# A change to a kernel

A Trainium2 kernel in Tile. Each change is traced through the code before it is run; then its result is given, and at the end why.

## The inputs

From the reference program:

~~~python
D_MODEL = 1024
BATCH = 1
SEQ = 128
DEPTH = 2
DEC_BATCH = 1
DEC_SEQ = 512
PAST_LEN = 256
GRID_W = 64
HEAD_DIM = 64
N_Q_HEADS = 8
N_KV_HEADS = 2
GQA_GROUP = N_Q_HEADS // N_KV_HEADS
ATTN_W = N_Q_HEADS * HEAD_DIM
KV_W = N_KV_HEADS * HEAD_DIM
ROPE_AXIS_PAIRS = HEAD_DIM // 4
ROPE_THETA = 10000.0
Q_BLOCK = 128
SSM_W = D_MODEL // 2
SSM_GROUP = 16
N_SSM_GROUPS = SSM_W // SSM_GROUP
STATE_P = 64
DT_MIN = 1e-3
DT_MAX = 1e-1
FOURIER_W = D_MODEL // 2
FOURIER_GROUPS = 4
FOURIER_GW = FOURIER_W // FOURIER_GROUPS
N_BRANCH = 3
D_IN = ATTN_W + 2 * KV_W + SSM_W + FOURIER_W + N_BRANCH * D_MODEL
SPLITS = [ATTN_W, ATTN_W + KV_W, ATTN_W + 2 * KV_W, ATTN_W + 2 * KV_W + SSM_W,
          ATTN_W + 2 * KV_W + SSM_W + FOURIER_W]
D_FF = ((8 * D_MODEL // 3 + 127) // 128) * 128
CONV_W = 3
EPS = 1e-6
ALPHA = (2 * DEPTH) ** 0.25
BETA = (8 * DEPTH) ** -0.25
kernel_name = "hybrid_diffusion_prefix_trunk_step"
~~~

The reference program's inputs, by name, type and shape:

~~~text
x_prompt: float32 [1, 128, 1024]
x_sample: float32 [1, 512, 1024]
c: float32 [1, 1024]
cache_k: float32 [1, 2, 256, 2, 64]
cache_v: float32 [1, 2, 256, 2, 64]
state_ssm: float32 [1, 2, 2, 32, 64, 2]
c_ctx: float32 [1024]
w_ada: float32 [2, 1024, 6144]
b_ada: float32 [2, 6144]
w_in: float32 [2, 1024, 4864]
q_norm_g: float32 [2, 64]
k_norm_g: float32 [2, 64]
ssm_a_re: float32 [2, 2, 32, 64]
ssm_a_im: float32 [2, 2, 32, 64]
ssm_log_dt: float32 [2, 2, 32]
ssm_b_re: float32 [2, 2, 32, 64, 16]
ssm_b_im: float32 [2, 2, 32, 64, 16]
ssm_c_re: float32 [2, 2, 32, 16, 64]
ssm_c_im: float32 [2, 2, 32, 16, 64]
ssm_d: float32 [2, 512]
w_glu: float32 [2, 512, 512]
b_glu: float32 [2, 512]
w_br_attn: float32 [2, 512, 1024]
w_br_ssm: float32 [2, 512, 1024]
w_br_four: float32 [2, 512, 1024]
w_out: float32 [2, 1024, 1024]
ln1_g: float32 [2, 1024]
ln1_b: float32 [2, 1024]
w_up: float32 [2, 1024, 5632]
conv_w: float32 [2, 3, 5632]
conv_b: float32 [2, 5632]
w_down: float32 [2, 2816, 1024]
ln2_g: float32 [2, 1024]
ln2_b: float32 [2, 1024]
~~~

## The kernel

This version passes the check below. Parts that the changes do not touch are left out, as marked.

~~~python
import math
from contextlib import ExitStack
import numpy as np
import concourse.bass as bass
import concourse.tile as tile
from concourse import mybir
from concourse._compat import with_exitstack
F32 = mybir.dt.float32
F32R = mybir.dt.float32r
I32 = mybir.dt.int32
AF = mybir.ActivationFunctionType
OP = mybir.AluOpType
AX = mybir.AxisListType
PSUM = bass.MemoryType.PSUM
DRAM = bass.MemoryType.DRAM
P = 128
NL = 2
D = 1024
KT = 8
NTOK = 640
HW = (256, 384)
HS = (slice(0, 256), slice(256, 640))
HB = (0, 256, 640)
NPR = 128
NFF = 22
ALPHA = (2 * NL) ** 0.25
EPS = 1e-6
SEG = {0: [(0, 128, 0), (128, 256, 1)], 1: [(0, 384, 1)]}
NCH = 80
VP = 65
class Trunk:
    def __init__(self, ctx, tc, ins, outs):
        self.ctx, self.tc, self.nc = ctx, tc, tc.nc
        self.i, self.o = ins, outs
        tp = tc.tile_pool
        self.const = ctx.enter_context(tp(name="const", bufs=1))
        self.wp = ctx.enter_context(tp(name="wp", bufs=1))
        self.main = ctx.enter_context(tp(name="main", bufs=1))
        self.small = ctx.enter_context(tp(name="small", bufs=1))
# ... lines 40 to 54 stand in the diff
        self.mmx = n
        def off():
            self.mmx = 0
        st.callback(off)
        return st
    def ld(self, dst, src):
        return self.nc.sync.dma_start(dst, src)
    def split(self, h, l, src):
        nc = self.nc
        nc.scalar.copy(h, src)
        nc.vector.tensor_tensor(l, src, h.bitcast(F32), OP.subtract)
    def wunit(self, src, n=1024):
        raw = self.wp.tile([P, 1024], F32, name="wraw", tag="wraw", bufs=3)
        self.ld(raw[:, :n], src)
        h = self.wp.tile([P, 1024], F32R, name="wh", tag="wh", bufs=4)
        l = self.wp.tile([P, 1024], F32R, name="wl", tag="wl", bufs=4)
        self.split(h[:, :n], l[:, :n], raw[:, :n])
        return h, l
    def mm3(self, ps, pairs):
        mm = self.nc.tensor.matmul
        n = len(pairs)
        for j, (wh, wl, xh, xl) in enumerate(pairs):
# ... lines 77 to 79 left out
    def stream(self, tiles, operand, consume, lag):
        loaded = {}
        n = len(tiles)
        def go(j, half):
            key, src, width, offs = tiles[j]
            if src not in loaded:
                loaded[src] = self.wunit(self.usrc(src), width)
            h, l = loaded[src]
            pairs = []
# ... lines 89 to 100 stand in the diff
        name, idx = src
        ap = self.i[name]
# ... lines 103 to 109 stand in the diff
        nc.vector.tensor_scalar(out.bitcast(I32), a.bitcast(I32), -1.0, float(0x5F3759DF), op0=OP.mult, op1=OP.add)
        nc.vector.tensor_scalar(a, v, -0.5, None, op0=OP.mult)
        for _ in range(iters):
            nc.vector.tensor_tensor(b, out, out, OP.mult)
            nc.vector.tensor_tensor(b, b, a, OP.mult)
            nc.vector.scalar_tensor_tensor(out, b, 1.5, out, OP.add, OP.mult)
    def constants(self):
        nc, c = self.nc, self.const
        self.ident = c.tile([P, P], F32, name="ident")
        self.ld(self.ident, self.i["ident"])
        self.ones = c.tile([P, P], F32, name="ones")
        nc.vector.memset(self.ones, 1.0 / D)
        self.x0 = None
    def silu_c(self):
        nc, s = self.nc, self.small
        cv = s.tile([P, KT, 2], F32, name="cv")
        self.ld(cv, self.i["cvec"])
        t = s.tile([P, KT, 2], F32, name="cvt")
        nc.scalar.activation(t, cv, AF.Tanh, scale=0.5)
# ... lines 129 to 133 left out
        for l in range(NL):
            self.mod.append(s.tile([P, 6, KT, 2], F32, name=f"mod{l}"))
            b = s.tile([P, 6, KT], F32, name=f"bada{l}")
            self.ld(b, self.i["b_ada"][l])
            self.bada.append(b)
        self.adar = s.tile([P, 256], F32, name="adar")
# ... lines 140 to 155 stand in the diff
        src = pt[:, :256].rearrange("p (h j q) -> p h j q", h=2, j=4)
# ... lines 157 to 162 stand in the diff
        return t
    def derive_u(self, l):
        nc, s, m = self.nc, self.small, self.mod[l]
        sc = s.tile([P, KT, 2], F32, name=f"su{l}")
# ... lines 167 to 189 left out
    def modsplit(self, src, half, sc, sh, dt, uh, ul):
        nc = self.nc
        t = self.main.tile([P, 384], F32, name="ut", tag="ut", bufs=2)[:, :HW[half]]
        for a, b, v in SEG[half]:
            nc.scalar.activation(uh[:, dt, a:b], src[:, a:b], AF.Identity, bias=sh[:, dt, v:v + 1], scale=sc[:, dt, v:v + 1])
            nc.vector.tensor_scalar(t[:, a:b], src[:, a:b], sc[:, dt, v:v + 1], sh[:, dt, v:v + 1], op0=OP.mult, op1=OP.add)
        nc.vector.tensor_tensor(ul[:, dt], t, uh[:, dt].bitcast(F32), OP.subtract)
    def utiles(self):
        t = {}
        for half in range(2):
# ... lines 200 to 243 stand in the diff
        s = self.small
        p = self.prep
# ... lines 246 to 248 left out
        with tc.tile_pool(name="zoh", bufs=1, side="right") as z:
# ... lines 250 to 351 left out
    def ssm_prep(self, l):
# ... lines 353 to 357 left out
        gl = slice(l * 32, (l + 1) * 32)
        with tc.tile_pool(name=f"prep{l}", bufs=1, side="right") as z, tc.tile_pool(name=f"prps{l}", bufs=1, space=PSUM, side="right") as zp:
            raw = {}
            for n in ("b_re", "b_im", "c_re", "c_im"):
                raw[n] = z.tile([P, 32, 16], F32, name=n)
                self.ld(raw[n], self.i[n][l])
            br, bi, cr, ci = (raw[n] for n in ("b_re", "b_im", "c_re", "c_im"))
# ... lines 365 to 376 left out
            t1 = z.tile([P, 32, 16], F32, name="pt1")
            f = [self.fzero[:, ri, gl].unsqueeze(2).broadcast_to((P, 32, 16)) for ri in range(2)]
            for ri, (x, y, op) in enumerate(((br, bi, OP.subtract), (bi, br, OP.add))):
                V.tensor_tensor(t1, f[0], x, OP.mult)
                V.tensor_tensor(bb[:, ri, :32], f[1], y, OP.mult)
                V.tensor_tensor(bb[:, ri, :32], t1, bb[:, ri, :32], op)
            for d in range(2):
                r = slice(64 * d, 64 * d + 64)
# ... lines 385 to 391 stand in the diff
                def lb(tab):
                    return tab[:, gg].unsqueeze(3).broadcast_to(shp)
                def nb(x):
                    return x[:, gs].unsqueeze(2).broadcast_to(shp)
                def prod(tab, out, ri, a, b, op):
                    ta = z.tile([P, 4, 8, 16], F32, name="pa", tag="pa", bufs=2)
# ... lines 398 to 407 left out
                for hh in range(2):
                    pt = zp.tile([P, 512], F32, name="ptp", tag="ptp", bufs=2)
# ... lines 410 to 438 left out
        for ch in range(8):
# ... lines 440 to 452 left out
        gl = slice(l * 32, (l + 1) * 32)
# ... lines 454 to 466 left out
    def ssm_out(self, l, z, zp, V, U, yd):
        nc = self.nc
        fw, bw = slice(0, 64), slice(64, 128)
        for hf in range(2):
            Y = z.tile([P, 16, NCH], F32, name="Yh", tag="Yh", bufs=1)
            for c4 in range(4):
# ... lines 473 to 485 left out
                for t in range(8):
                    src = pd[g0:g0 + 4, :, (7 - t) * 16:(7 - t) * 16 + P].rearrange("g n q -> n g q")
# ... lines 488 to 504 left out
    def layer(self, l):
        nc, tc = self.nc, self.tc
        st = ExitStack()
        u = self.u
        i = self.i
        sd = self.dram.tile([512, 8, NCH], F32, name=f"sd{l}")
        yd = self.dram.tile([512, 8, NCH], F32, name=f"yd{l}")
        td = self.dram.tile([24, P, NTOK], F32, name=f"td{l}")
        def uop(half, kt, key):
            return u[half, "h"][:, kt], u[half, "l"][:, kt]
# ... lines 515 to 520 stand in the diff
        sre = {}
        def take_s(ct, half, ps):
            if half == 0:
                sre[ct] = z.tile([P, 8, NCH], F32, name="sre", tag="sre", bufs=2)
            nc.scalar.copy(sre[ct][:, :, HB[half] // 8:HB[half + 1] // 8], ps.rearrange("p (c t) -> p t c", t=8))
            if half == 1:
                self.ld(sd[ct * P:(ct + 1) * P], sre[ct])
        self.stream([wz(j) for j in range(4)], uop, take_s, 1)
        U = z.tile([P, 32, NCH], F32, name="U")
        for t in range(8):
            self.ld(U[t * 16:(t + 1) * 16], sd[:, t, :].rearrange("(g n) c -> n g c", n=16))
        X = self.main.tile([P, 5248], F32, name="Vst", tag="X", bufs=1)
        V = X.rearrange("p (s q) -> p s q", q=64)
# ... lines 534 to 566 stand in the diff
            src = yb[:, ct, :, HB[half] // 8:HB[half + 1] // 8].rearrange("p t c -> p c t")
            t3 = t.rearrange("p (c t) -> p c t", t=8)
            nc.vector.scalar_tensor_tensor(t3, t3, 1.0, src, OP.add, OP.mult)
            nc.scalar.activation(sh[half][:, ct], t, AF.Copy, scale=0.25)
            nc.vector.scalar_tensor_tensor(sl[half][:, ct], t, 0.25, sh[half][:, ct].bitcast(F32), OP.mult, OP.subtract)
        self.stream([(ct, ("w_glu", (l, ct // 2)), 1024, [(ct % 2) * 512 + kt * P for kt in range(4)]) for ct in range(4)],
                    lambda half, kt, key: (gh[half][:, kt], glo[half][:, kt]), take_glu, 1)
        s1.close()
        m = {}
        def branch(bi, first, last, operand, mh=None):
# ... lines 577 to 583 stand in the diff
                if first:
                    nc.vector.scalar_tensor_tensor(acc, t, 1.0, ps, OP.add, OP.mult)
# ... lines 586 to 588 left out
                if last:
                    self.split(mh[half, "h"][:, dt], mh[half, "l"][:, dt], acc)
            self.stream([(dt, ("w_br", (l, bi, dt // 2)), 1024, [(dt % 2) * 512 + kt * P for kt in range(4)]) for dt in range(8)],
                        operand, take, 1)
# ... lines 593 to 606 stand in the diff
        self.ln[l] = self.lnp(l)
        g1, g2, a2, c2 = self.derive(l)
        r = self.main.tile([P, 5248], F32, name="rt", tag="X", bufs=1)
        rh = [r[:, KT * HB[h]:KT * HB[h + 1]].rearrange("p (k t) -> p k t", k=KT) for h in range(2)]
# ... lines 611 to 617 stand in the diff
                x = rh[half][:, dt, a:b]
                nc.vector.scalar_tensor_tensor(x, ps[:, a:b], g[:, dt, v:v + 1], x, OP.mult, OP.add)
        def take_out(dt, half, ps):
            resid(dt, half, ps, g1)
            self.ln_add(lst, half, rh[half], dt)
            if dt == KT - 1:
                if not u2:
                    u2.update(self.utiles())
                self.ln_finish(lst[half], rh[half], half, a2, c2, self.ln[l][:, 0], self.ln[l][:, 1], u2)
        self.stream([(dt, ("w_out", (l, dt)), 1024, [kt * P for kt in range(8)]) for dt in range(8)],
                    lambda half, kt, key: (mh[half, "h"][:, kt], mh[half, "l"][:, kt]), take_out, 2)
# ... lines 629 to 637 stand in the diff
            nc.gpsimd.tensor_scalar(r[:, dt], r[:, dt], g[:, dt:dt + 1], b[:, dt:dt + 1], op0=OP.mult, op1=OP.add)
        if out is not None:
            self.ld(out[:, :, HS[half]], r)
    def fourier(self, l, uop, wz, fh, fl):
        nc, tc = self.nc, self.tc
        with tc.tile_pool(name=f"fou{l}", bufs=1, side="right") as z, tc.tile_pool(name=f"foup{l}", bufs=1, space=PSUM, side="right") as zp:
            fT = z.tile([P, 4, NTOK], F32, name="fT")
            def take_f(j, half, ps):
                nc.scalar.copy(fT[:, j - 4, HS[half]], ps)
            self.stream([wz(4 + j) for j in range(4)], uop, take_f, 1)
            cd = z.tile([P, 256], F32, name="cd")
            self.ld(cd, self.i["dft_c"])
            lp = z.tile([P, 2, P], F32, name="lp")
            self.ld(lp, self.i["dft_p"])
            ls = z.tile([P, 4, 2, 258], F32, name="ls")
            self.ld(ls, self.i["dft_s"])
            for g in range(4):
                ab = z.tile([P, 5, 256], F32, name="ab", tag="ab", bufs=2)
                for tt in range(5):
                    ps = zp.tile([P, 512], F32, name="psa", tag="psa", bufs=3)
                    nc.tensor.matmul(ps[:, :256], fT[:, g, tt * P:(tt + 1) * P], cd, start=True, stop=True)
                    nc.scalar.copy(ab[:, tt], ps[:, :256])
                f = z.tile([P, NTOK], F32, name="fo", tag="fo", bufs=2)
                ps = zp.tile([P, 512], F32, name="psp", tag="psa", bufs=3)
                for q in range(2):
                    nc.tensor.matmul(ps[:, :P], ab[:, 0, q * P:(q + 1) * P], lp[:, q], start=q == 0, stop=q == 1)
                nc.scalar.copy(f[:, :P], ps[:, :P])
                pq = []
                for q in range(2):
                    ps = zp.tile([P, 512], F32, name="psq", tag="psa", bufs=3)
                    for kt in range(4):
                        nc.tensor.matmul(ps[:, :258], ab[:, 1 + kt, q * P:(q + 1) * P], ls[:, kt, q], start=kt == 0, stop=kt == 3)
                    pq.append(ps)
                qs = z.tile([P, 258], F32, name="qs", tag="qs", bufs=2)
                nc.scalar.copy(qs, pq[1][:, :258])
                nc.vector.tensor_tensor(f[:, P:P + 257], pq[0][:, :257], qs[:, :257], OP.add)
# ... lines 674 to 680 stand in the diff
        def lhs(tt, n, kt):
# ... lines 682 to 804 stand in the diff
        nb = 1 if nk == 1 else 2
        S = zp.tile([P, 2, 512], F32, name="S", tag="S", bufs=2)
        for b in range(nb):
            k0 = 0 if nk == 1 else P + b * 384
            for hl in range(2):
                nc.tensor.matmul(S[:, b, :w], q, kt[:, hl, k0:k0 + w], start=hl == 0, stop=hl == 1)
        sv = S[:, :nb, :w]
        st = z.tile([P, 4], F32, name="st", tag="st", bufs=4)
        nc.vector.tensor_reduce(st[:, 0:1], sv, AX.XY, OP.max)
        nc.vector.tensor_scalar(st[:, 1:2], st[:, 0:1], -0.125, None, op0=OP.mult)
        p = z.tile([P, 768], F32, name="prob", tag="prob", bufs=2)
        pv = p[:, :nb * w].rearrange("p (b w) -> p b w", b=nb)
        nc.scalar.activation(pv, sv, AF.Exp, bias=st[:, 1:2], scale=0.125, accum_out=st[:, 2:3])
        nc.vector.reciprocal(st[:, 3:4], st[:, 2:3])
# ... lines 819 to 825 stand in the diff
    def ffn(self, l, u2, rh, resid, g2):
        nc, tc = self.nc, self.tc
# ... lines 828 to 837 stand in the diff
                pst, act = {}, {}
                def take_up(j, half, ps):
# ... lines 840 to 842 left out
                    A, B = pst.pop((j, 0)), pst.pop((j, 1))
# ... lines 844 to 896 left out
        return ap
    def run(self, layers=NL):
# ... lines 899 to 926 stand in the diff
@with_exitstack
def trunk_kernel(ctx, tc, ins, outs, layers=NL):
    Trunk(ctx, tc, ins, outs).run(layers)
OUTS = {
    "y": (P, KT, NTOK),
    "k": (NL, P, P),
# ... lines 933 to 935 left out
def _layout(a):
    f = np.float32
    A = {k: np.asarray(v) for k, v in a.items()}
# ... lines 939 to 945 left out
    def units(w, n):
# ... lines 947 to 961 left out
    t1 = np.repeat(c, 2, axis=1)
    t2 = np.stack([-s, s], -1).reshape(n, 64)
    r["rope"] = np.stack([t1, t2], 0).reshape(2, 4, P, 64).transpose(2, 0, 1, 3).astype(f)
    for nm, src in (("ck", "cache_k"), ("cv", "cache_v")):
# ... lines 966 to 971 left out
    for nm in ("b_re", "b_im"):
        r[nm] = A["ssm_" + nm].transpose(0, 1, 3, 2, 4).reshape(NL, P, 32, 16)
    for nm in ("c_re", "c_im"):
# ... lines 975 to 991 left out
    cv = np.concatenate([A["conv_w"], A["conv_b"][:, None]], 1).reshape(NL, 4, 2, NFF, P)
# ... lines 993 to 1003 left out
def _collect(res):
    y = res["y"].transpose(1, 0, 2).reshape(D, NTOK).T
    yp = np.ascontiguousarray(y[:NPR])[None]
# ... lines 1007 to 1011 left out
def kernel(**inputs):
    import concourse.bacc as _bacc
    import concourse.tile as _tile
# ... lines 1015 to 1017 left out
    for name, a in _layout(inputs).items():
        arrays[f"in_{name}_dram"] = a
# ... lines 1020 to 1026 stand in the diff
~~~

## The check

Each version is built for the chip and then run in the instruction-level simulator with its race detector on. The run must end, and the outputs must be finite and agree with the reference within bounds. A version can fail by a data race, a semaphore race, a deadlock, NaN or inf, wrong values, a read of memory that it has not written, or a refusal by the build. The simulator fills memory that was never written with NaN and refuses most reads of bytes that still belong to an earlier tile. Tile gives a tile its slot at its first write; tiles of one tag take their slots in the order in which the code first writes them, while other ready work may be reordered; a deadlock over slots is found when the kernel is built. The race detector takes semaphore waits and drains, with what follows from them, as order. Queue order serves between TensorE's matmuls and transposes, except in the row-tile case below; on another engine it does not order a compute instruction's write after an earlier compute instruction's read, whatever the distance. It also counts as data races, when nothing orders them, two engines on one PSUM bank and 32-partition quadrant, reads included; two matmuls from different row tiles of one tiling mode into one bank and quadrant; and two Pool instructions in which different Q7 cores both read or both write the same 16 partitions, the cores being counted from each operand's start partition. A wait on an engine's compute instruction covers its earlier compute instructions. Most reads of SBUF or PSUM bytes last written under another tensor's name are refused, padding included.

## Change 1, to the kernel above

~~~diff
--- before.py
+++ after.py
@@ -40,15 +40,12 @@
         self.ps = ctx.enter_context(tp(name="ps", bufs=1, space=PSUM))
         self.dram = ctx.enter_context(tp(name="scr", bufs=1, space=DRAM))
         self.engs = [self.nc.vector, self.nc.gpsimd]
-    def psum(self, tag, shape=(P, 512), pool=None, bufs=None):
-        b = {"sd": 1}.get(tag, bufs)
-        return (pool or self.ps).tile(list(shape), F32, name="ps_" + tag, tag=tag, bufs=b)
-    def mmbank(self):
+    def mmbank(self, nm):
         k = self.mmi % (2 + self.mmx)
         self.mmi += 1
         if k < 2:
-            return self.ps.tile([P, 512], F32, name="ps_mm", tag="mm", bufs=2)
-        return self.mmpool.tile([P, 512], F32, name="ps_mx", tag="mx", bufs=self.mmx)
+            return self.ps.tile([P, 512], F32, name="mm_" + nm, tag="mm", bufs=2)
+        return self.mmpool.tile([P, 512], F32, name="mm_" + nm, tag="mx", bufs=self.mmx)
     def mmextra(self, n):
         st = ExitStack()
         self.mmpool = st.enter_context(self.tc.tile_pool(name=f"mmx{self.mmi}", bufs=1, space=PSUM))
@@ -89,12 +86,13 @@
             for kt, o in enumerate(offs):
                 xh, xl = operand(half, kt, key)
                 pairs.append((h[:, o:o + P], l[:, o:o + P], xh, xl))
-            ps = self.mmbank()
+            ps = self.mmbank(src[0])
             self.mm3(ps[:, :HW[half]], pairs)
             consume(key, half, ps[:, :HW[half]])
         for j in range(n + lag):
             if j < n:
                 go(j, 0)
+            self.fill()
             if j >= lag:
                 go(j - lag, 1)
     def usrc(self, src):
@@ -103,7 +101,7 @@
         for k in idx:
             ap = ap[k]
         return ap
-    def rsqrt(self, out, v, tmp, shape_n, iters=3):
+    def rsqrt(self, out, v, tmp, iters=3):
         nc = self.nc
         a, b = tmp
         nc.vector.tensor_scalar(a.bitcast(I32), v.bitcast(I32), 1, None, op0=OP.logical_shift_right)
@@ -140,16 +138,17 @@
         nc.vector.memset(self.adar, 0.0)
     def ada(self, l, vec):
         nc = self.nc
-        ps = self.psum("sd")
+        ps = self.adp.tile([P, 512], F32, name="adps", tag="ad", bufs=1)
         for kt in range(KT):
             raw = self.wp.tile([P, 1024], F32, name="araw", tag="wraw", bufs=3)
             self.ld(raw, self.i["w_ada"][l][vec][kt])
             for j in range(4):
                 nc.tensor.matmul(ps[32 * j:32 * j + 2, :256], self.cs[:, kt, :], raw[:, 256 * j:256 * (j + 1)],
                                  start=kt == 0, stop=kt == KT - 1, tile_position=(0, 32 * j))
+            yield
         for j in range(4):
             nc.scalar.copy(self.adar[32 * j:32 * j + 2, :], ps[32 * j:32 * j + 2, :256])
-        pt = self.psum("sd")
+        pt = self.adp.tile([P, 512], F32, name="adpt", tag="ad", bufs=1)
         for h in range(2):
             nc.tensor.transpose(pt[:, h * P:(h + 1) * P], self.adar[:, h * P:(h + 1) * P], self.ident)
         m = self.mod[l][:, vec]
@@ -157,6 +156,19 @@
         for v in range(2):
             nc.vector.tensor_tensor(m[:, :, v].rearrange("p (j h) -> p h j", h=2), src[:, :, :, v],
                                     self.bada[l][:, vec].rearrange("p (j h) -> p h j", h=2), OP.add)
+        yield
+    def fill(self, n=1):
+        while n and self.fillers:
+            if next(self.fillers[0], "end") == "end":
+                self.fillers.pop(0)
+            else:
+                n -= 1
+    def adpool(self, names):
+        st = ExitStack()
+        self.adp = st.enter_context(self.tc.tile_pool(name=f"adp{self.mmi}", bufs=1, space=PSUM))
+        self.fillers = [self.ada(l, v) for l, v in names]
+        st.callback(lambda: self.fill(1 << 30))
+        return st
     def lnp(self, l):
         t = self.small.tile([P, 4, KT], F32, name=f"lnp{l}")
         self.ld(t, self.i["lnp"][l])
@@ -200,44 +212,53 @@
             for n in ("h", "l"):
                 t[half, n] = self.main.tile([P, KT, HW[half]], F32R, name=f"u{n}{half}", tag=f"U{half}", bufs=2)
         return t
-    def ln_begin(self):
-        return {}
+    def shift(self, r):
+        nc = self.nc
+        n = r.shape[2]
+        s = self.main.tile([P, 384], F32, name="shs", tag="lns", bufs=4)[:, :n]
+        nc.gpsimd.tensor_tensor(s, r[:, 0], r[:, 1], OP.add)
+        for dt in range(2, KT):
+            nc.gpsimd.tensor_tensor(s, s, r[:, dt], OP.add)
+        ps = self.mmbank("shift")
+        nc.tensor.matmul(ps[:, :n], self.ones, s, start=True, stop=True)
+        for dt in range(KT):
+            nc.vector.tensor_tensor(r[:, dt], r[:, dt], ps[:, :n], OP.subtract)
     def ln_add(self, st, half, r, dt):
         nc = self.nc
-        if dt == 1:
-            s = st[half] = self.main.tile([P, 384], F32, name="lns", tag="lns", bufs=2)[:, :HW[half]]
-            nc.vector.tensor_tensor(s, r[:, 0], r[:, 1], OP.add)
-        elif dt > 1:
-            s = st[half]
-            nc.vector.tensor_tensor(s, s, r[:, dt], OP.add)
-    def ln_half(self, st, r):
+        n = HW[half]
+        sq = self.main.tile([P, 384], F32, name="lnsq", tag="lnsq", bufs=2)[:, :n]
+        eng = nc.gpsimd if dt < 6 else nc.vector
+        if dt == 0:
+            st[half] = [self.main.tile([P, 384], F32, name=f"ln{x}", tag="lns", bufs=4)[:, :n] for x in "sq"]
+            s, q = st[half]
+            nc.scalar.activation(q, r[:, 0], AF.Square)
+            return
+        s, q = st[half]
+        nc.scalar.activation(sq, r[:, dt], AF.Square)
+        eng.tensor_tensor(s, r[:, 0] if dt == 1 else s, r[:, dt], OP.add)
+        eng.tensor_tensor(q, q, sq, OP.add)
+    def ln_half(self, st, n):
         nc, m = self.nc, self.main
-        nt = r.shape[2] // P
-        n = nt * P
-        ps = self.psum("sd")
-        nc.tensor.matmul(ps[:, :n], self.ones, st, start=True, stop=True)
-        q = m.tile([P, 384], F32, name="lnq", tag="lns", bufs=2)[:, :n]
-        for dt in range(KT):
-            nc.vector.tensor_tensor(r[:, dt], r[:, dt], ps[:, :n], OP.subtract)
-            sq = m.tile([P, 384], F32, name="lnsq", tag="lnsq", bufs=2)[:, :n]
-            nc.scalar.activation(sq, r[:, dt], AF.Square)
-            if dt == 0:
-                q0 = sq
-            elif dt == 1:
-                nc.vector.tensor_tensor(q, q0, sq, OP.add)
-            else:
-                nc.vector.tensor_tensor(q, q, sq, OP.add)
-        pv = self.psum("sd")
-        for j in range(nt):
-            nc.tensor.matmul(pv[:, j:j + 1], q[:, j * P:(j + 1) * P], self.ones[:, 0:1], start=True, stop=True)
-        w = m.tile([P, 4, 4], F32, name="lnw", tag="lnw", bufs=2)
-        v, rs, t1, t2 = (w[:, k, :nt] for k in range(4))
-        nc.vector.tensor_scalar(v, pv[:, :nt], EPS / ALPHA ** 2, None, op0=OP.add)
-        self.rsqrt(rs, v, (t1, t2), 3)
-        pr = self.psum("sd")
-        for j in range(nt):
-            nc.tensor.matmul(pr[:, j * P:(j + 1) * P], w[:, 1, j:j + 1].broadcast_to((P, P)), self.ident, start=True, stop=True)
-        return pr
+        s, q = st
+        nt = n // P
+        pv = self.mmbank("lnv")
+        for k, x in enumerate((s, q)):
+            for j in range(nt):
+                nc.tensor.matmul(pv[:, 4 * k + j:4 * k + j + 1], x[:, j * P:(j + 1) * P], self.ones[:, 0:1], start=True, stop=True)
+        w = m.tile([P, 6, 4], F32, name="lnw", tag="lnw", bufs=2)
+        mu, v, rs, t1, t2, nm = (w[:, k, :nt] for k in range(6))
+        nc.vector.tensor_copy(mu, pv[:, :nt])
+        nc.vector.tensor_tensor(t1, mu, mu, OP.mult)
+        nc.vector.scalar_tensor_tensor(v, pv[:, 4:4 + nt], EPS / ALPHA ** 2, t1, OP.add, OP.subtract)
+        self.rsqrt(rs, v, (t1, t2))
+        nc.vector.tensor_tensor(nm, mu, rs, OP.mult)
+        out = []
+        for x in (2, 5):
+            pr = self.mmbank("lnb")
+            for j in range(nt):
+                nc.tensor.matmul(pr[:, j * P:(j + 1) * P], w[:, x, j:j + 1].broadcast_to((P, P)), self.ident, start=True, stop=True)
+            out.append(pr[:, :n])
+        return out
     def ssm_scalars(self):
         nc, tc = self.nc, self.tc
         G = NL * 32
@@ -385,7 +406,7 @@
                 V.tensor_copy(bz[r, d], bb[r])
             for ch in range(8):
                 g0 = ch * 4
-                eng = self.engs[ch % 2]
+                eng = self.engs[int(ch % 4 == 3)]
                 gs = slice(g0, g0 + 4)
                 gg = slice(l * 32 + g0, l * 32 + g0 + 4)
                 shp = (P, 4, 8, 16)
@@ -515,6 +536,7 @@
         def wz(j):
             return (j, ("wz", (l, j)), 1024, [kt * P for kt in range(8)])
         mx = self.mmextra(2)
+        ad = self.adpool([(0, v) for v in (2, 3, 4, 5)] if l == 0 else [])
         s1 = ExitStack()
         z = s1.enter_context(tc.tile_pool(name=f"ssm{l}", bufs=1, side="right"))
         zp = s1.enter_context(tc.tile_pool(name=f"ssmp{l}", bufs=1, space=PSUM, side="right"))
@@ -534,33 +556,33 @@
         self.ssm_scan(l, z, zp, V, U)
         self.ssm_out(l, z, zp, V, U, yd)
         s1.close()
+        gt = {}
+        def take_gate(j, half, ps):
+            if half == 0:
+                gt[j] = self.main.tile([P, NTOK], F32, name="gt", tag="gt", bufs=3)
+            nc.scalar.activation(gt[j][:, HS[half]], ps, AF.Tanh, scale=0.5)
+            if half == 1:
+                self.ld(td[j - 8], gt[j])
+        self.stream([wz(16 + j) for j in range(16)], uop, take_gate, 1)
         br = st.enter_context(tc.tile_pool(name=f"br{l}", bufs=1, side="right"))
+        def brtiles(nm):
+            return [br.tile([P, 4, HW[h]], F32R, name=f"{nm}{h}", tag=f"BR{h}", bufs=3) for h in range(2)]
         s1 = ExitStack()
         z = s1.enter_context(tc.tile_pool(name=f"glu{l}", bufs=1, side="right"))
         yb = z.tile([P, 4, 8, NCH], F32, name="yb")
         for ct in range(4):
             self.ld(yb[:, ct], yd[ct * P:(ct + 1) * P])
-        gh = [br.tile([P, 4, HW[h]], F32R, name=f"gh{h}", tag=f"BR{h}", bufs=3) for h in range(2)]
-        glo = [br.tile([P, 4, HW[h]], F32R, name=f"gl{h}", tag=f"BR{h}", bufs=3) for h in range(2)]
+        gh, glo = ([z.tile([P, 4, HW[h]], F32R, name=f"{n}{h}") for h in range(2)] for n in ("gh", "gl"))
         for half in range(2):
             for ct in range(4):
                 src = yb[:, ct, :, HB[half] // 8:HB[half + 1] // 8].rearrange("p t c -> p c t")
                 h = gh[half][:, ct].rearrange("p (c t) -> p c t", t=8)
                 nc.scalar.copy(h, src)
                 nc.vector.tensor_tensor(glo[half][:, ct].rearrange("p (c t) -> p c t", t=8), src, h.bitcast(F32), OP.subtract)
-        gt = {}
-        def take_gate(j, half, ps):
-            if half == 0:
-                gt[j] = self.main.tile([P, NTOK], F32, name="gt", tag="gt", bufs=2)
-            nc.scalar.activation(gt[j][:, HS[half]], ps, AF.Tanh, scale=0.5)
-            if half == 1:
-                self.ld(td[j - 8], gt[j])
-        self.stream([wz(8 + j) for j in range(24)], uop, take_gate, 1)
         bg = self.small.tile([P, 4], F32, name=f"bg{l}")
         self.ld(bg, i["b_glu"][l])
         nc.vector.tensor_scalar(bg, bg, 0.5, None, op0=OP.mult)
-        sh = [br.tile([P, 4, HW[h]], F32R, name=f"sh{h}", tag=f"BR{h}", bufs=3) for h in range(2)]
-        sl = [br.tile([P, 4, HW[h]], F32R, name=f"sl{h}", tag=f"BR{h}", bufs=3) for h in range(2)]
+        sh, sl = brtiles("sh"), brtiles("sl")
         def take_glu(ct, half, ps):
             t = z.tile([P, 384], F32, name="glut", tag="glut", bufs=2)[:, :HW[half]]
             nc.scalar.activation(t, ps, AF.Tanh, scale=0.25, bias=bg[:, ct:ct + 1])
@@ -577,7 +599,7 @@
             tl = {}
             def take(dt, half, ps):
                 if half == 0:
-                    tl[dt] = self.main.tile([P, NTOK], F32, name="tl", tag="tl", bufs=2)
+                    tl[dt] = self.main.tile([P, NTOK], F32, name="tl", tag="gt", bufs=3)
                     self.ld(tl[dt], td[bi * 8 + dt])
                 t = tl[dt][:, HS[half]]
                 acc = m["t"][:, dt, HS[half]]
@@ -593,14 +615,16 @@
         xm = self.main.tile([P, 5248], F32, name="mt", tag="X", bufs=1)
         m["t"] = xm[:, :5120].rearrange("p (k t) -> p k t", t=NTOK)
         branch(1, True, False, lambda half, kt, key: (sh[half][:, kt], sl[half][:, kt]))
-        fh = [br.tile([P, 4, HW[h]], F32R, name=f"fh{h}", tag=f"BR{h}", bufs=3) for h in range(2)]
-        fl = [br.tile([P, 4, HW[h]], F32R, name=f"fl{h}", tag=f"BR{h}", bufs=3) for h in range(2)]
+        fh, fl = brtiles("fh"), brtiles("fl")
         self.fourier(l, uop, wz, fh, fl)
+        z = st.enter_context(tc.tile_pool(name=f"att{l}", bufs=1, side="right"))
+        QT, KTt, vt = self.qkv(l, z)
+        self.stream([wz(8 + j) for j in range(8)], uop, take_gate, 1)
+        ad.close()
         mx.close()
         branch(2, False, False, lambda half, kt, key: (fh[half][:, kt], fl[half][:, kt]))
-        ah = [br.tile([P, 4, HW[h]], F32R, name=f"ah{h}", tag=f"BR{h}", bufs=3) for h in range(2)]
-        al = [br.tile([P, 4, HW[h]], F32R, name=f"al{h}", tag=f"BR{h}", bufs=3) for h in range(2)]
-        self.attention(l, ah, al)
+        ah, al = brtiles("ah"), brtiles("al")
+        self.attention(l, QT, KTt, vt, ah, al)
         mh = self.utiles()
         branch(0, False, True, lambda half, kt, key: (ah[half][:, kt], al[half][:, kt]), mh)
         st.close()
@@ -611,7 +635,9 @@
         xsrc = self.i["xt"] if l == 0 else self.xd
         for half in range(2):
             self.ld(rh[half], xsrc[:, :, HS[half]])
-        lst = self.ln_begin()
+        for half in range(2):
+            self.shift(rh[half])
+        lst = {}
         u2 = {}
         def resid(dt, half, ps, g):
             for a, b, v in SEG[half]:
@@ -629,9 +655,10 @@
         self.ffn(l, u2, rh, resid, g2)
     def ln_finish(self, s, r, half, a, c, g, b, u, out=None):
         nc = self.nc
-        pr = self.ln_half(s, r)
+        pr, pn = self.ln_half(s, HW[half])
         for dt in range(KT):
-            nc.vector.tensor_tensor(r[:, dt], r[:, dt], pr[:, :HW[half]], OP.mult)
+            nc.vector.tensor_tensor(r[:, dt], r[:, dt], pr, OP.mult)
+            nc.vector.tensor_tensor(r[:, dt], r[:, dt], pn, OP.subtract)
             if u is not None:
                 self.modsplit(r[:, dt], half, a, c, dt, u[half, "h"], u[half, "l"])
         for dt in range(KT):
@@ -674,7 +701,7 @@
                 nc.vector.tensor_tensor(f[:, P + 257:][:, ::-1], pq[0][:, 1:256], qs[:, 1:256], OP.subtract)
                 for half in range(2):
                     self.split(fh[half][:, g], fl[half][:, g], f[:, HS[half]])
-    def attention(self, l, ah, al):
+    def qkv(self, l, z):
         nc, tc, i = self.nc, self.tc, self.i
         V = nc.vector
         u = self.u
@@ -682,123 +709,124 @@
             half = int(tt >= 2)
             a = tt * P - HB[half]
             return u[half, n][:, kt, a:a + P]
-        with tc.tile_pool(name=f"att{l}", bufs=1, side="right") as z:
-            KTt = z.tile([P, 2, 2, 896], F32R, name="KTt")
-            vt = z.tile([P, 7, P], F32, name="vt")
-            QT = []
-            with tc.tile_pool(name=f"qkv{l}", bufs=1, side="right") as y, \
-                    tc.tile_pool(name=f"qkvp{l}", bufs=1, space=PSUM, side="right") as yp:
-                rt = y.tile([P, 2, 4, 64], F32, name="rope")
-                self.ld(rt, i["rope"])
-                gq = y.tile([P, 2, 2, 64], F32, name="gq")
-                self.ld(gq, i["qkg"][l].partition_broadcast(P))
-                tab = {}
-                for w in range(2):
-                    for q in range(2):
-                        tab[w, q] = y.tile([P, 4, 64], F32, name=f"rt{w}{q}")
-                        V.tensor_tensor(tab[w, q], rt[:, q], gq[:, w, q].unsqueeze(1).broadcast_to((P, 4, 64)), OP.mult)
-                self.ld(vt[:, 5:7], i["cv"][l])
-                ck = y.tile([P, 2, P], F32, name="ck")
-                self.ld(ck, i["ck"][l])
-                def ksplit(src, kt0):
-                    ks = y.tile([P, 2, 2, 2, 64], F32R, name="ks", tag="ks", bufs=2)
-                    s = src.rearrange("p (k d) -> p k d", k=2).unsqueeze(2).broadcast_to((P, 2, 2, 64))
-                    nc.scalar.copy(ks[:, 0], s)
-                    V.tensor_tensor(ks[:, 1], s, ks[:, 0].bitcast(F32), OP.subtract)
-                    pt = yp.tile([P, 512], F32, name="ptk", tag="ptk", bufs=2)
-                    for hl in range(2):
-                        for kv in range(2):
-                            nc.tensor.transpose(pt[:, (kv * 2 + hl) * P:(kv * 2 + hl + 1) * P],
-                                                ks[:, hl, kv].rearrange("p a d -> p (a d)").bitcast(F32), self.ident)
-                    nc.scalar.copy(KTt[:, :, :, kt0 * P:(kt0 + 1) * P], pt.rearrange("p (k h t) -> p k h t", k=2, h=2))
-                for c in range(2):
-                    ksplit(ck[:, c], 5 + c)
-                def project(chunk):
-                    units = [self.wunit(i["wqkv"][l][chunk][h]) for h in range(2)]
-                    nh = 2 if chunk == 2 else 4
-                    raw = y.tile([P, 5, 256], F32, name="qraw", tag="qraw", bufs=2)
-                    ms = y.tile([P, 5, 4], F32, name="ms", tag="ms", bufs=2)
+        KTt = z.tile([P, 2, 2, 896], F32R, name="KTt")
+        vt = z.tile([P, 7, P], F32, name="vt")
+        QT = [self.main.tile([P, 8, HW[h]], F32R, name=f"qt{h}", tag=f"U{h}", bufs=2) for h in range(2)]
+        with tc.tile_pool(name=f"qkv{l}", bufs=1, side="right") as y, \
+                tc.tile_pool(name=f"qkvp{l}", bufs=1, space=PSUM, side="right") as yp:
+            rt = y.tile([P, 2, 4, 64], F32, name="rope")
+            self.ld(rt, i["rope"])
+            gq = y.tile([P, 2, 2, 64], F32, name="gq")
+            self.ld(gq, i["qkg"][l].partition_broadcast(P))
+            tab = {}
+            for w in range(2):
+                for q in range(2):
+                    tab[w, q] = y.tile([P, 4, 64], F32, name=f"rt{w}{q}")
+                    V.tensor_tensor(tab[w, q], rt[:, q], gq[:, w, q].unsqueeze(1).broadcast_to((P, 4, 64)), OP.mult)
+            self.ld(vt[:, 5:7], i["cv"][l])
+            ck = y.tile([P, 2, P], F32, name="ck")
+            self.ld(ck, i["ck"][l])
+            def ksplit(src, kt0):
+                ks = y.tile([P, 2, 2, 2, 64], F32R, name="ks", tag="ks", bufs=2)
+                s = src.rearrange("p (k d) -> p k d", k=2).unsqueeze(2).broadcast_to((P, 2, 2, 64))
+                nc.scalar.copy(ks[:, 0], s)
+                V.tensor_tensor(ks[:, 1], s, ks[:, 0].bitcast(F32), OP.subtract)
+                pt = yp.tile([P, 512], F32, name="ptk", tag="ptk", bufs=2)
+                for hl in range(2):
+                    for kv in range(2):
+                        nc.tensor.transpose(pt[:, (kv * 2 + hl) * P:(kv * 2 + hl + 1) * P],
+                                            ks[:, hl, kv].rearrange("p a d -> p (a d)").bitcast(F32), self.ident)
+                nc.scalar.copy(KTt[:, :, :, kt0 * P:(kt0 + 1) * P], pt.rearrange("p (k h t) -> p k h t", k=2, h=2))
+            for c in range(2):
+                ksplit(ck[:, c], 5 + c)
+            def project(chunk):
+                units = [self.wunit(i["wqkv"][l][chunk][h]) for h in range(2)]
+                nh = 2 if chunk == 2 else 4
+                raw = y.tile([P, 5, 256], F32, name="qraw", tag="qraw", bufs=2)
+                ms = y.tile([P, 5, 4], F32, name="ms", tag="ms", bufs=2)
+                for tt in range(5):
+                    ps = self.mmbank("qkv")
+                    k = 0
+                    for kt in range(8):
+                        h, lo = units[kt // 4]
+                        c0 = (kt % 4) * 256
+                        for lt, w in ((lhs(tt, "h", kt), h), (lhs(tt, "h", kt), lo), (lhs(tt, "l", kt), h)):
+                            nc.tensor.matmul(ps[:, :256], lt, w[:, c0:c0 + 256], start=k == 0, stop=k == 23)
+                            k += 1
+                    nc.scalar.copy(raw[:, tt], ps[:, :256])
+                    sq = y.tile([P, 256], F32, name="sq", tag="t2", bufs=2)
+                    nc.scalar.activation(sq[:, :nh * 64], ps[:, :nh * 64], AF.Square, scale=0.125)
+                    V.tensor_reduce(ms[:, tt, :nh], sq[:, :nh * 64].rearrange("p (h d) -> p h d", d=64), AX.X, OP.add)
+                return raw, ms
+            def finish(chunk, raw, ms):
+                nh = 2 if chunk == 2 else 4
+                rs = y.tile([P, 5, 4], F32, name="rs", tag="rs", bufs=2)
+                ta = y.tile([P, 2, 5, 4], F32, name="rta", tag="rta", bufs=2)
+                V.tensor_scalar(ms[:, :, :nh], ms[:, :, :nh], EPS, None, op0=OP.add)
+                self.rsqrt(rs[:, :, :nh], ms[:, :, :nh], (ta[:, 0, :, :nh], ta[:, 1, :, :nh]))
+                x = raw[:, :, :nh * 64].rearrange("p t (h d) -> p t h d", d=64)
+                V.tensor_tensor(x, x, rs[:, :, :nh].unsqueeze(3).broadcast_to((P, 5, nh, 64)), OP.mult)
+                w = 1 if chunk == 2 else 0
+                V.tensor_tensor(x[:, 0], x[:, 0], gq[:, w, 0].unsqueeze(1).broadcast_to((P, nh, 64)), OP.mult)
+                for tt in range(1, 5):
+                    t2 = y.tile([P, 4, 64], F32, name="t2", tag="t2", bufs=2)
+                    xs = x[:, tt].rearrange("p h (i j) -> p h i j", j=2)[:, :, :, ::-1]
+                    s2 = tab[w, 1][:, tt - 1].rearrange("p (i j) -> p i j", j=2).unsqueeze(1).broadcast_to((P, nh, 32, 2))
+                    V.tensor_tensor(t2[:, :nh].rearrange("p h (i j) -> p h i j", j=2), xs, s2, OP.mult)
+                    V.tensor_tensor(x[:, tt], x[:, tt], tab[w, 0][:, tt - 1].unsqueeze(1).broadcast_to((P, nh, 64)), OP.mult)
+                    V.tensor_tensor(x[:, tt], x[:, tt], t2[:, :nh], OP.add)
+                if chunk == 2:
+                    self.ld(self.o["k"][l], raw[:, 0, :P])
+                    self.ld(self.o["v"][l], raw[:, 0, P:])
+                    nc.scalar.copy(vt[:, 0:5], raw[:, :, P:])
                     for tt in range(5):
-                        ps = yp.tile([P, 512], F32, name="psq", tag="psq", bufs=1)
-                        k = 0
-                        for kt in range(8):
-                            h, lo = units[kt // 4]
-                            c0 = (kt % 4) * 256
-                            for lt, w in ((lhs(tt, "h", kt), h), (lhs(tt, "h", kt), lo), (lhs(tt, "l", kt), h)):
-                                nc.tensor.matmul(ps[:, :256], lt, w[:, c0:c0 + 256], start=k == 0, stop=k == 23)
-                                k += 1
-                        nc.scalar.copy(raw[:, tt], ps[:, :256])
-                        sq = y.tile([P, 256], F32, name="sq", tag="t2", bufs=2)
-                        nc.scalar.activation(sq[:, :nh * 64], ps[:, :nh * 64], AF.Square, scale=0.125)
-                        V.tensor_reduce(ms[:, tt, :nh], sq[:, :nh * 64].rearrange("p (h d) -> p h d", d=64), AX.X, OP.add)
-                    return raw, ms
-                def finish(chunk, raw, ms):
-                    nh = 2 if chunk == 2 else 4
-                    rs = y.tile([P, 5, 4], F32, name="rs", tag="rs", bufs=2)
-                    ta = y.tile([P, 2, 5, 4], F32, name="rta", tag="rta", bufs=2)
-                    V.tensor_scalar(ms[:, :, :nh], ms[:, :, :nh], EPS, None, op0=OP.add)
-                    self.rsqrt(rs[:, :, :nh], ms[:, :, :nh], (ta[:, 0, :, :nh], ta[:, 1, :, :nh]), 20)
-                    x = raw[:, :, :nh * 64].rearrange("p t (h d) -> p t h d", d=64)
-                    V.tensor_tensor(x, x, rs[:, :, :nh].unsqueeze(3).broadcast_to((P, 5, nh, 64)), OP.mult)
-                    w = 1 if chunk == 2 else 0
-                    V.tensor_tensor(x[:, 0], x[:, 0], gq[:, w, 0].unsqueeze(1).broadcast_to((P, nh, 64)), OP.mult)
-                    for tt in range(1, 5):
-                        t2 = y.tile([P, 4, 64], F32, name="t2", tag="t2", bufs=2)
-                        xs = x[:, tt].rearrange("p h (i j) -> p h i j", j=2)[:, :, :, ::-1]
-                        s2 = tab[w, 1][:, tt - 1].rearrange("p (i j) -> p i j", j=2).unsqueeze(1).broadcast_to((P, nh, 32, 2))
-                        V.tensor_tensor(t2[:, :nh].rearrange("p h (i j) -> p h i j", j=2), xs, s2, OP.mult)
-                        V.tensor_tensor(x[:, tt], x[:, tt], tab[w, 0][:, tt - 1].unsqueeze(1).broadcast_to((P, nh, 64)), OP.mult)
-                        V.tensor_tensor(x[:, tt], x[:, tt], t2[:, :nh], OP.add)
-                    if chunk == 2:
-                        self.ld(self.o["k"][l], raw[:, 0, :P])
-                        self.ld(self.o["v"][l], raw[:, 0, P:])
-                        nc.scalar.copy(vt[:, 0:5], raw[:, :, P:])
-                        for tt in range(5):
-                            ksplit(raw[:, tt, :P], tt)
-                        return
-                    qt = self.main.tile([P, 4, NTOK], F32R, name="qt", tag="U1", bufs=2)
-                    QT.append(qt)
-                    for tt in range(5):
-                        qs = y.tile([P, 4, 2, 64], F32R, name="qs", tag="qs", bufs=2)
-                        nc.scalar.copy(qs[:, :, 0], x[:, tt])
-                        V.tensor_tensor(qs[:, :, 1], x[:, tt], qs[:, :, 0].bitcast(F32), OP.subtract)
-                        pt = yp.tile([P, 512], F32, name="ptq", tag="ptk", bufs=2)
-                        for h in range(4):
-                            nc.tensor.transpose(pt[:, h * P:(h + 1) * P], qs[:, h].rearrange("p a d -> p (a d)").bitcast(F32), self.ident)
-                        nc.scalar.copy(qt[:, :, tt * P:(tt + 1) * P], pt.rearrange("p (h t) -> p h t", h=4))
-                p2, p0 = project(2), project(0)
-                finish(2, *p2)
-                p1 = project(1)
-                finish(0, *p0)
-                finish(1, *p1)
-            with tc.tile_pool(name=f"attp{l}", bufs=1, space=PSUM, side="right") as zp, tc.tile_pool(name=f"atts{l}", bufs=1, side="right") as z:
-                groups = [("p", [0]), ("s", [0, 1]), ("s", [2, 3])]
-                for kind, qbs in groups:
-                    for pair in range(4):
-                        nk = 1 if kind == "p" else 6
-                        nq = len(qbs) * P
-                        PT = [z.tile([P, 6, 256], F32, name="PT", tag="PT", bufs=3) for _ in range(2)]
+                        ksplit(raw[:, tt, :P], tt)
+                    return
+                for tt in range(5):
+                    qs = y.tile([P, 4, 2, 64], F32R, name="qs", tag="qs", bufs=2)
+                    nc.scalar.copy(qs[:, :, 0], x[:, tt])
+                    V.tensor_tensor(qs[:, :, 1], x[:, tt], qs[:, :, 0].bitcast(F32), OP.subtract)
+                    pt = yp.tile([P, 512], F32, name="ptq", tag="ptk", bufs=2)
+                    for h in range(4):
+                        nc.tensor.transpose(pt[:, h * P:(h + 1) * P], qs[:, h].rearrange("p a d -> p (a d)").bitcast(F32), self.ident)
+                    o = tt * P - HB[tt >= 2]
+                    nc.scalar.copy(QT[tt >= 2][:, chunk * 4:chunk * 4 + 4, o:o + P], pt.rearrange("p (h t) -> p h t", h=4))
+            p2, p0 = project(2), project(0)
+            finish(2, *p2)
+            p1 = project(1)
+            finish(0, *p0)
+            finish(1, *p1)
+        return QT, KTt, vt
+    def attention(self, l, QT, KTt, vt, ah, al):
+        nc, tc = self.nc, self.tc
+        with tc.tile_pool(name=f"attp{l}", bufs=1, space=PSUM, side="right") as zp, tc.tile_pool(name=f"atts{l}", bufs=1, side="right") as z:
+            groups = [("p", [0]), ("s", [0, 1]), ("s", [2, 3])]
+            for kind, qbs in groups:
+                for pair in range(4):
+                    nk = 1 if kind == "p" else 6
+                    nq = len(qbs) * P
+                    PT = [z.tile([P, 6, 256], F32, name="PT", tag="PT", bufs=3) for _ in range(2)]
+                    for hh in range(2):
+                        hd = pair * 2 + hh
+                        kv = hd // 4
+                        for qi, qb in enumerate(qbs):
+                            tt = 0 if kind == "p" else 1 + qb
+                            q0 = tt * P - HB[tt >= 2]
+                            self.softmax(z, zp, QT[tt >= 2][:, hd, q0:q0 + P], KTt[:, kv], nk, PT[hh][:, :, qi * P:(qi + 1) * P])
+                    po = self.mmbank("pv")
+                    kv = pair // 2
+                    for kt in range(nk):
+                        vk = kt if kind == "p" else kt + 1
                         for hh in range(2):
-                            hd = pair * 2 + hh
-                            kv = hd // 4
-                            qt = QT[hd // 4]
-                            for qi, qb in enumerate(qbs):
-                                q0 = 0 if kind == "p" else P + qb * P
-                                self.softmax(z, zp, qt[:, hd % 4, q0:q0 + P], KTt[:, kv], nk, PT[hh][:, :, qi * P:(qi + 1) * P])
-                        po = zp.tile([P, 512], F32, name="po", tag="pt", bufs=1)
-                        kv = pair // 2
-                        for kt in range(nk):
-                            vk = kt if kind == "p" else kt + 1
-                            for hh in range(2):
-                                nc.tensor.matmul(po[64 * hh:64 * hh + 64, :nq], vt[:, vk, kv * 64:kv * 64 + 64], PT[hh][:, kt, :nq],
-                                                 start=kt == 0, stop=kt == nk - 1, tile_position=(0, 64 * hh), skip_group_check=True)
-                        t0 = 0 if kind == "p" else P + qbs[0] * P
-                        for half in range(2):
-                            o = HB[half]
-                            a, b = max(t0, o), min(t0 + nq, HB[half + 1])
-                            if a < b:
-                                self.split(ah[half][:, pair, a - o:b - o], al[half][:, pair, a - o:b - o],
-                                           po[:, a - t0:b - t0])
+                            nc.tensor.matmul(po[64 * hh:64 * hh + 64, :nq], vt[:, vk, kv * 64:kv * 64 + 64], PT[hh][:, kt, :nq],
+                                             start=kt == 0, stop=kt == nk - 1, tile_position=(0, 64 * hh), skip_group_check=True)
+                    t0 = 0 if kind == "p" else P + qbs[0] * P
+                    for half in range(2):
+                        o = HB[half]
+                        a, b = max(t0, o), min(t0 + nq, HB[half + 1])
+                        if a < b:
+                            self.split(ah[half][:, pair, a - o:b - o], al[half][:, pair, a - o:b - o],
+                                       po[:, a - t0:b - t0])
     def softmax(self, z, zp, q, kt, nk, dst):
         nc = self.nc
         w = P if nk == 1 else 384
@@ -819,7 +847,7 @@
         nc.vector.tensor_scalar(p[:, :nb * w], p[:, :nb * w], st[:, 3:4], None, op0=OP.mult)
         for b in range(0, nk, 3):
             n = min(3, nk - b)
-            pt = zp.tile([P, 512], F32, name="pt", tag="pt", bufs=1)
+            pt = zp.tile([P, 512], F32, name="pt", tag="pt", bufs=2)
             for j in range(n):
                 nc.tensor.transpose(pt[:, j * P:(j + 1) * P], p[:, (b + j) * P:(b + j + 1) * P], self.ident)
             nc.scalar.copy(dst[:, b:b + n], pt[:, :n * P].rearrange("p (j t) -> p j t", j=n))
@@ -828,10 +856,10 @@
         cw = self.small.tile([P, 2 * NFF, 4], F32, name=f"cw{l}")
         self.ld(cw, self.i["conv"][l])
         chunks = [(0, 8), (8, 16), (16, 22)]
-        lst = self.ln_begin()
+        lst = {}
         last = l == NL - 1
         nu = {}
-        with tc.tile_pool(name=f"ffn{l}", bufs=1, side="right") as z, self.mmextra(5):
+        with tc.tile_pool(name=f"ffn{l}", bufs=1, side="right") as z, self.mmextra(5), self.adpool([(l + 1, v) for v in range(6)] if l + 1 < NL else []):
             for ci, (c0, c1) in enumerate(chunks):
                 n = c1 - c0
                 hh = {(half, x): z.tile([P, 8, HW[half]], F32R, name="hh", tag=f"hh{half}", bufs=3) for half in range(2) for x in "hl"}
@@ -899,28 +927,28 @@
         nc, tc = self.nc, self.tc
         self.wbd, self.wcd, self.pd = {}, {}, {}
         self.mmi = self.mmx = 0
+        self.fillers = []
         self.ln = {}
         self.constants()
         self.silu_c()
-        self.ada(0, 1)
-        self.ada(0, 0)
+        with self.adpool([(0, 1), (0, 0)]):
+            pass
         xs = self.main.tile([P, 5248], F32, name="xs", tag="X", bufs=1)
         xs = [xs[:, KT * HB[h]:KT * HB[h + 1]].rearrange("p (k t) -> p k t", k=KT) for h in range(2)]
         for half in range(2):
             self.ld(xs[half], self.i["xt"][:, :, HS[half]])
         with tc.tile_pool(name="prept", bufs=1, side="right") as self.prep:
             self.ssm_scalars()
-            for l in range(NL):
-                self.ssm_prep(l)
+            self.ssm_prep(0)
+            late = tc.cur_priority
+            tc.cur_priority += 4000
+            self.ssm_prep(1)
+            tc.cur_priority = late
         sc, sh = self.derive_u(0)
         self.u = self.utiles()
         for half in range(2):
             for dt in range(KT):
                 self.modsplit(xs[half][:, dt], half, sc, sh, dt, self.u[half, "h"], self.u[half, "l"])
-        for vec in (2, 3, 4, 5):
-            self.ada(0, vec)
-        for vec in range(6):
-            self.ada(1, vec)
         self.xd = self.dram.tile([P, KT, NTOK], F32, name="xd")
         for l in range(layers):
             self.layer(l)
@@ -1020,7 +1048,7 @@
         ins[name] = nc.dram_tensor(f"in_{name}_dram", a.shape, mybir.dt.from_np(a.dtype), kind="ExternalInput").ap()
     for name, shape in OUTS.items():
         outs[name] = nc.dram_tensor(f"out_{name}_dram", shape, F32, kind="ExternalOutput").ap()
-    with _tile.TileContext(nc) as tc:
+    with _tile.TileContext(nc, schedule_with_timeline_sim=True) as tc:
         trunk_kernel(tc, ins, outs)
     r = _run(nc, [arrays], core_ids=[0])
     return _collect({n: r.results[0][f"out_{n}_dram"] for n in OUTS})
~~~

### Trace

1. Hunks in order.
- `psum` goes and `mmbank(nm)` names its tile; `ps` loses tag `sd` (1 bank) and keeps `mm` (2).
- `stream` passes `src[0]` and calls `self.fill()` each trip.
- `rsqrt` loses `shape_n`.
- `ada` becomes a generator on tag `ad` in a PSUM pool from `adpool`.
- `shift` is new; `ln_add` and `ln_half` change, with tag `lns` at 4 slots.
- `ssm_prep` now gives Pool the products of ch 3 and 7 only.
- `layer` opens `ad`, moves gates 16..31 before the glu and 8..15 after `qkv`, moves `gh`/`glo` to the glu pool, and shares tag `gt`.
- `ln_finish` multiplies, then subtracts.
- `attention` splits into `qkv` and `attention`; QT goes to tags U0/U1; `pt` gets 2 slots.
- `ffn` opens `adpool` for layer l+1.
- `run` delays `ssm_prep(1)` in priority; the context takes a timeline option.

2. PSUM banks, of 8. In the layer: mm 2 + mx 2 + ad 1 = 5, where it was mm 2 + sd 1 + mx 2 = 5, so the unseen `ssmp` need is unchanged. Fourier adds `psa` 3, giving 8. `qkvp` adds `ptk` 2, giving 7. In attention `ad` and `mx` are closed: mm 2 + S 2×2 + pt 2 = 8. FFN: 2 + 5 + 1 = 8. Every printed phase fits. Left-side closes run `ad.close()` before `mx.close()`, last in first out. On the right, `att` opens after `br` and the inner pools close before `st.close()`.

3. Generator. `ada` yields 8 times in the kt loop and once at the end. `next(self.fillers[0], "end")` returns None at a yield, and the finished generator is popped. In `adpool`, the callback is pushed after the pool, so it runs before the pool closes; `with self.adpool([(0, 1), (0, 0)]): pass` issues both vectors completely. Layer 0 has 4×9 = 36 steps, and trips before `ad.close()` are 5+17+5+9+5+9 = 50; the rest would be drained anyway. `derive(l)` comes after that close, so vectors 2..5 have been issued.

4. Are partial sums safe across yields? The bank belongs to `ad` alone. The four column tiles write rows 32j..32j+1, in distinct quadrants; the Trainium skill's PSUM page makes the cleared region the bank times the written quadrants, so j=1's start leaves j=0's bits alone. All use row 0, so no row-tile conflict. `pt` follows `ps` in one slot, after the copies to `adar`; `adar` was memset whole, so the 128-row transpose reads written bytes. `araw` shares `wraw`, consumed at once by its four matmuls.

5. Layer 1 modulation is now issued inside layer 0's FFN: 6×9 = 54 steps, vectors 0 and 1 within the first 18. Up streams appear to supply two tiles per column unit (16, 16, 12), before down streams. Where `derive_u(1)` is called lies in lines 844 to 896, left out. A call beside the final LN would come after more than 18 trips; the printed top of `ffn` does not call it. The point stays open only there.

6. LN statistics. `shift` sums r over 8 tiles on Pool (SBUF only), multiplies by `ones` = 1/D and subtracts the mean from r; LN is invariant to that. `ln_add` dt 0 writes q; dt 1 writes s from `r[:, 0]` and r1; dt 2..7 accumulate, Vector taking over at 6. The first `sq` at dt 0 is never written and takes no slot. Slots: two shift tiles end with their matmuls; then q0, s0, q1, s1 need exactly 4. `pv` columns j and 4+j are written for j < nt and those are the ones read. Views are mu, v, rs, t1, t2, nm = 0..5, and `(2, 5)` picks rs and nm. v = q + eps − mu², and r·rs − mu·rs is right. Each Vector instruction has one PSUM tensor.

7. With mmx = 0, `take_out`'s last trip uses banks A (ps), B (pv), A (pr), B (pn). A is freed by `resid`, B by the copy to mu and the v instruction, all earlier in code. The rotation does not close a cycle.

8. Slots of U0/U1. u's h and l fill both slots of each tag; QT[0] is the third tile of U0. But `self.stream([wz(8 + j) ...], uop, take_gate, 1)` comes after `qkv` and still reads u. Does QT wait for readers that wait for QT? The gate matmuls read u and `wh`/`wl`, write mm/mx banks, and end in `gt`. Project(2), (0), (1) all precede the first QT copy; raw has 2 slots, and project(1)'s takes the one `finish(2)` frees, with no QT use. So no weight slot or mm bank depends on QT. Only `ptk` and `qs` fill up behind the blocked copies, and the gates use neither. The gates are ready work that may pass the blocked copies; u is then released and QT written. A delay, not a cycle. `mh` takes u's other slot and later QT's after attention reads it.

9. Gates. First stream keys 16..31 write td[8..23]; branches 1 and 2 read td 8..15 and 16..23. Keys 8..15 write td[0..7] before branch 0. `gt` and `tl` use 3 slots with two alive. BR slots: sh, sl, fh, then fl takes sh's after branch 1 or sl's, ah takes the other, al takes fh's or fl's after branch 2; code order suits each.

10. QT indices: tt 0,1 go to offsets 0,128 of QT[0]; tt 2..4 to 0,128,256 of QT[1]; chunk*4 picks heads. Attention uses the same offsets. The old `20` was `shape_n`, so iterations stay 3. The `gh`/`glo` names differ per tile, as with the `raw` tiles named by n.

11. Space: main gains 3072 for lns and loses 2560 from gt/tl; glu grows by 20480 to 33792 beside br, still below the attention peak of br + att + qkv. `ssm_prep(1)` waits only on earlier code, so the priority offset delays later users of its bytes without a loop.

12. Forecast: no printed line gives a failure. The riskiest access is QT's write into u's slots, closed by the gate stream needing nothing from QT. Remaining doubt is the unseen `derive_u` place, the empty `adpool([])` pools, and builder scheduling.

Verdict before the run: it passes the check (chance of passing: 70 in 100).

### Result

The version passed the check.

## Why change 1 passed

A near version deadlocked:

~~~text
DeadlockException: Deadlock detected!
Tile wh_4989 (needed by I-4991, InstTensorCopy from kernel.py::61) is waiting for a slot of tag 'wh' (without tag= or offset=, a tile's tag is its name) of pool 'wp' (bufs=4); all of that tag's slots are held by wh_4590, wh_4596, wh_4749, wh_4755.
Tile araw_5337 (needed by I-5338, InstDMACopy from kernel.py::58) is waiting for a slot of tag 'wraw' of pool 'wp' (bufs=3); all of that tag's slots are held by wraw_4987, wraw_4993, wraw_5304.
Tile fl0_4106 (needed by I-4420, InstTensorTensor from kernel.py::62) is waiting for a slot of tag 'BR0' of pool 'br0' (bufs=3); all of that tag's slots are held by fh0_4104, sh0_3910, sl0_3912.
[cut]
~~~

From that version to this one:

~~~diff
--- before.py
+++ after.py
@@ -595,11 +595,4 @@
                     lambda half, kt, key: (gh[half][:, kt], glo[half][:, kt]), take_glu, 1)
         s1.close()
-        fh, fl = brtiles("fh"), brtiles("fl")
-        self.fourier(l, uop, wz, fh, fl)
-        z = st.enter_context(tc.tile_pool(name=f"att{l}", bufs=1, side="right"))
-        QT, KTt, vt = self.qkv(l, z)
-        self.stream([wz(8 + j) for j in range(8)], uop, take_gate, 1)
-        ad.close()
-        mx.close()
         m = {}
         def branch(bi, first, last, operand, mh=None):
@@ -623,4 +616,11 @@
         m["t"] = xm[:, :5120].rearrange("p (k t) -> p k t", t=NTOK)
         branch(1, True, False, lambda half, kt, key: (sh[half][:, kt], sl[half][:, kt]))
+        fh, fl = brtiles("fh"), brtiles("fl")
+        self.fourier(l, uop, wz, fh, fl)
+        z = st.enter_context(tc.tile_pool(name=f"att{l}", bufs=1, side="right"))
+        QT, KTt, vt = self.qkv(l, z)
+        self.stream([wz(8 + j) for j in range(8)], uop, take_gate, 1)
+        ad.close()
+        mx.close()
         branch(2, False, False, lambda half, kt, key: (fh[half][:, kt], fl[half][:, kt]))
         ah, al = brtiles("ah"), brtiles("al")
~~~

The tightest place is tag `BR0` and `BR1` of pool `br`, `bufs=3`, which serves `sh`, `sl`, `fh`, `fl`, `ah`, `al`. With `sh` and `sl` live and `fh` in the third slot, `fl` can be written only after `branch(1, True, False, ...)` has finished reading `sh` or `sl` of that half, since it needs one of their slots. Here that call stands before `fh, fl = brtiles("fh"), brtiles("fl")`, so everything `fl` waits for is earlier code.

The near version ran `fourier`, `qkv` and the gate stream before branch 1. Its message names exactly this: `fl0_4106` waits while `BR0` is held by `fh0_4104, sh0_3910, sl0_3912`. Branch 1 also needs weight tiles of tag `wh`, and tiles of one tag are first written in code order, so it queues behind `wh_4989`, which waits while the tag's four slots are held by `wh_4590, wh_4596, wh_4749, wh_4755`. These pairs are likely the `wunit` tiles of `project(2)` and `project(0)`, with `wh_4989` from `project(1)`; likely they are stuck because `qkv` needs the space of the unfinished `fourier` pools (the printed part of the message does not name that link). `araw_5337` is likely a filler stuck behind the same `wraw` slots.

The deciding rule, slot at first write in code order per tag, is Tile's; the message shows the held slots.

On a chip. No chip run of this version is shown, and a pass in the simulator leaves that open.

The trace in hindsight. The forecast was right. Step 9 decided it: "fl takes sh's after branch 1" (or sl's) is the fact whose reversal deadlocked the near version, though it got one sentence and the weight-tag link was not drawn. The counts hold: 36 filler steps against 50 trips, 8 banks in fourier, attention and FFN, 33792 bytes in the glu pool, three `BR` slots. Step 5 left the place of `derive_u(1)` open, and the forecast left the empty `adpool([])` open; the pass settles both for the simulator. Step 11's "waits only on earlier code" and step 5's two tiles per column unit rested on left-out lines.

To carry over. When a block that fills a shared tag is moved ahead of the block that frees its slots, check whether the freeing block also needs slots of another tag, such as the weight tiles, queued behind the moved work.
